# A change to a kernel

A Trainium2 kernel in Tile for eight cores. Each change is traced through the code before it is run; then its result is given, and at the end why.

## The inputs

From the reference program:

~~~python
D_MODEL = 1024
BATCH = 1
SEQ = 128
DEPTH = 1
DEC_BATCH = 1
DEC_SEQ = 256
PAST_LEN = 128
GRID_W = 64
D_MIX = D_MODEL
D_RNN = D_MIX // 2
D_FOURIER = D_MIX - D_RNN
RNN_HEADS = 8
RNN_HEAD_DIM = D_RNN // RNN_HEADS
CONV_W = 4
CONV_LEFT = 2
RG_C = 8.0
FOURIER_GROUPS = 4
FOURIER_GROUP_DIM = D_FOURIER // FOURIER_GROUPS
D_IN = 2 * D_RNN + D_FOURIER
N_GROUPS = 4
EXPERTS_PER_GROUP = 4
N_EXPERTS = N_GROUPS * EXPERTS_PER_GROUP
TOP_K = 2
D_EXPERT = D_MODEL // 2
ALPHA = (2.0 * DEPTH) ** 0.25
BETA = (8.0 * DEPTH) ** -0.25
LN_EPS = 1e-5
N_MOD = 6
kernel_name = "hybrid_rglru_fnet_hmoe_flow_step"
~~~

The reference program's inputs, by name, type and shape, before any split over the cores:

~~~text
x_prompt: bfloat16 [1, 128, 1024]
x_sample: bfloat16 [1, 256, 1024]
state_rglru: bfloat16 [1, 1, 2, 512]
c: bfloat16 [1, 1024]
c_ctx: bfloat16 [1024]
ln_in_g: bfloat16 [1024]
ln_in_b: bfloat16 [1024]
w_ada: bfloat16 [1, 1024, 6144]
b_ada: bfloat16 [1, 6144]
w_in: bfloat16 [1, 1024, 1536]
conv_w: bfloat16 [1, 4, 512]
conv_b: bfloat16 [1, 512]
rg_wa: bfloat16 [1, 2, 8, 64, 64]
rg_ba: bfloat16 [1, 2, 512]
rg_wi: bfloat16 [1, 2, 8, 64, 64]
rg_bi: bfloat16 [1, 2, 512]
rg_lam: bfloat16 [1, 2, 512]
fn_w: bfloat16 [1, 4, 128, 128]
fn_b: bfloat16 [1, 512]
w_out: bfloat16 [1, 1024, 1024]
ln1_g: bfloat16 [1, 1024]
ln1_b: bfloat16 [1, 1024]
router_g_w: bfloat16 [1, 1024, 4]
router_g_b: bfloat16 [1, 4]
router_e_w: bfloat16 [1, 1024, 16]
router_e_b: bfloat16 [1, 16]
ex_w_gate: bfloat16 [1, 16, 1024, 512]
ex_w_up: bfloat16 [1, 16, 1024, 512]
ex_w_down: bfloat16 [1, 16, 512, 1024]
ln2_g: bfloat16 [1, 1024]
ln2_b: bfloat16 [1, 1024]
~~~

## The kernel

This version passes the check below. Parts that the changes do not touch are left out, as marked.

~~~python
import numpy as np
import concourse.bass as bass
from concourse import mybir
A = mybir.AluOpType
AF = mybir.ActivationFunctionType
X = mybir.AxisListType.X
BF, F32, F16, I32, U32 = (mybir.dt.bfloat16, mybir.dt.float32, mybir.dt.float16,
                          mybir.dt.int32, mybir.dt.uint32)
GROUPS = [list(range(8))]
ALPHA = float(2.0 ** 0.25)
EPS = 1e-5
CAP = 112
def input_shard_spec():
    ax = ("core_a", "core_b", "hbm")
    return {
        "c": (None, ax), "c_ctx": (ax,), "state_rglru": (None, None, None, ax),
        "w_ada": (None, ax, None), "conv_w": (None, None, ax), "conv_b": (None, ax),
        "rg_wa": (None, None, ax, None, None), "rg_ba": (None, None, ax),
        "rg_wi": (None, None, ax, None, None), "rg_bi": (None, None, ax),
        "rg_lam": (None, None, ax),
        "fn_w": (None, ("core_a", "core_b"), None, "hbm"), "fn_b": (None, ax),
        "ex_w_gate": (None, ax, None, None), "ex_w_up": (None, ax, None, None),
        "ex_w_down": (None, ax, None, None),
    }
def _pos_embed():
    n, d = 256, 1024
    r = np.repeat(np.arange(4, dtype=np.float32), 64)
    col = np.tile(np.arange(64, dtype=np.float32), 4)
    q = d // 4
    freqs = (1.0 / (np.float32(10000.0) ** (np.arange(q, dtype=np.float32) / np.float32(q)))).astype(np.float32)
    ar, ac = r[:, None] * freqs[None], col[:, None] * freqs[None]
    return np.concatenate([np.sin(ar), np.cos(ar), np.sin(ac), np.cos(ac)], -1).astype(np.float32)
def _tables():
# ... lines 34 to 46 left out
    def dft(n):
        k = np.arange(n, dtype=np.float64)
        ang = 2 * np.pi * ((k[:, None] * k[None]) % n) / n
        return np.cos(ang) / np.sqrt(n), np.sin(ang) / np.sqrt(n)
    c1, s1 = dft(128)
    c2, s2 = dft(256)
    iota = np.tile(1 + np.arange(128)[None], (128, 1))
# ... lines 54 to 57 left out
    return ptab, sel, cst, np.concatenate([np.eye(128), np.tile(np.eye(64), (2, 2))], 1).astype(np.float16)
def kernel(tc, ins, outs):
    nc = tc.nc
    V, S, P, T, SP = nc.vector, nc.scalar, nc.gpsimd, nc.tensor, nc.sync
# ... lines 62 to 70 left out
    def after(ins_, *deps):
        for d in deps:
            tc.add_manual_dep(ins_.ins, d.name if hasattr(d, "name") else d.ins.name,
                              mybir.DependencyInfo(mybir.DependencyClass.Sync, mybir.DependencyReason.DATA),
                              reason="release")
        return ins_
    with tc.sbuf_pool(name="p", bufs=1) as pool, tc.psum_pool(name="ps", bufs=8) as pp:
        def sb(shape, dt, name, tag=None):
            return pool.tile(shape, dt, name=name, tag=tag or name)
        def ps(dt=F32, name="b"):
            return pp.tile([128, 512 if dt == F32 else 1024], dt, name=name, tag="b")
# ... lines 82 to 88 left out
        with tc.collective(replica_groups=GROUPS, sems=14,
                           shared_outs=[m1r[:], m2r[:], mixr[:], hall[:], cmb[:], y2r[:], fin[:]]) as cc:
            left = list(cc.sems)
            def exchange(out, in_, **kw):
                s = left.pop(0)
                inc = cc.remote_dma_broadcast_einops(out, in_, remote_sem=s, **kw)
                sent = cc.last_trigger
                cc.wait_inc(s, inc, acquire=[out])
                return sent
            ET = mybir.EngineType
# ... lines 99 to 102 left out
def body(nc, tc, ins, outs, sb, ps, after, exchange, off, tabs, bufs):
    V, S, P, T, SP = nc.vector, nc.scalar, nc.gpsimd, nc.tensor, nc.sync
    ptab_d, sel_d, cst_d, eye_d, ncst = tabs
    m1r, m2r, mixr, hall, cmb, y2r, fin = bufs
    def flat(t):
        return t[:].rearrange("p k q -> p (k q)")
    def bc(ap2, n):
        return ap2.unsqueeze(2).to_broadcast([ap2.shape[0], ap2.shape[1], n])
    def bk(ap2, n=8):
        return ap2.unsqueeze(1).to_broadcast([128, n, 48])
# ... lines 113 to 120 left out
    prm2 = sb([8, 128], BF, "prm2")
    prm3 = sb([25, 128], BF, "prm3")
    wi = sb([128, 8, 256], BF, "wi")
    wi_d = ins["w_in"][0].rearrange("(k p) f -> p k f", p=128)
    S.dma_start(out=cT[:, 1:2], in_=ins["c"][0].rearrange("(p f) -> p f", f=1))
    S.dma_start(out=lam[:], in_=ins["rg_lam"][0].rearrange("d (c f) -> (d c) f", f=1))
# ... lines 127 to 133 left out
    P.dma_start(out=eye2[:], in_=eye_d[:])
    def prm_load(E, t_, nm, i):
        src = ins[nm][:] if len(ins[nm].shape) == 1 else ins[nm][0]
        n = src.shape[0] // 128
        return E.dma_start(out=t_[i:i + n, :], in_=src.rearrange("(k p) -> k p", p=128))
# ... lines 139 to 142 left out
        P.dma_start(out=prm2[3:7, 64 * h:64 * h + 64], in_=ins["conv_w"][0])
# ... lines 144 to 150 left out
    SP.dma_start(out=wi[:, :, 0:64], in_=wi_d[:, :, bass.ds(spid * 64 + 512, 64)])
    eyeb = sb([128, 128], BF, "eyeb")
    onesw = sb([128, 128], BF, "onesw")
    ones16 = sb([128, 128], F16, "ones16")
# ... lines 155 to 157 left out
    wr = sb([128, 8, 24], F32, "wr")
    rb = sb([1, 24], F32, "rb")
    one1 = sb([1, 48], F32, "one1")
    io16u = sb([48, 16], U32, "io16u")
# ... lines 162 to 170 left out
    V.memset(one1[:], 1.0)
    V.memset(rb[:], -1e30)
    V.memset(wr[:], 0.0)
    V.memset(epst[:], EPS)
    def load_table(func):
        S.activation(dmy[:], dmy[:], func)
    def keep_warm(n, rhs=None):
        pw_ = ps(name="warmps")
        for _ in range(n):
            T.matmul(pw_[:, 0:512], lhsT=warm[:, 0:128], rhs=(rhs or warm)[:], start=True, stop=True)
    W = 386
    wabf = sb([128, 2, 128], BF, "wabf")
    pad = sb([128, W + 3], F16, "pad")
    mixb = sb([128, 8, 50], F16, "mixb")
    init = sb([128, 1], F32, "init")
# ... lines 186 to 190 left out
    junk = sb([128, 1024], BF, "junk")
    rstd = sb([128, 3], F32, "rstd")
    ce = sb([128, 2], F32, "ce")
    cs = sb([128, 2], F16, "cs")
# ... lines 195 to 197 left out
    xT = sb([128, 8, 384], F16, "xT")
    S.activation(ce[:], cT[:], AF.Exp, scale=-1.0)
    V.tensor_scalar(out=sp[:, 0:1], in0=lam[:], scalar1=-1.0, scalar2=None, op0=A.mult)
    V.tensor_tensor(out=sp[:, 1:2], in0=sp[:, 0:1], in1=lam[:], op=A.max)
    V.tensor_scalar(out=ce[:], in0=ce[:], scalar1=1.0, scalar2=None, op0=A.add)
    S.activation(sp[:, 2:3], sp[:, 1:2], AF.Exp, scale=-1.0)
    V.reciprocal(ce[:], ce[:])
    V.tensor_tensor(out=cs[:], in0=cT[:], in1=ce[:], op=A.mult)
    V.tensor_scalar(out=sp[:, 3:4], in0=sp[:, 2:3], scalar1=1.0, scalar2=None, op0=A.add)
# ... lines 207 to 217 left out
    m1s = sb([128, 32], F32, "m1s")
    S.activation(m1s[:], pm[:, 0:32], AF.Copy)
    S.activation(eyeb[:], eye[:], AF.Copy)
    P.memset(wabf[:], 0.0)
    P.memset(pad[:], 0.0)
    mod1_sent = exchange(m1r[:], m1s[:], repeat="R p f -> S p R f")
    def load(o_, i_):
        return after(SP.dma_start(out=o_, in_=i_), mod1_sent)
# ... lines 226 to 229 left out
    pt = ps(BF, "pt")
    prmT = sb([128, 104], F32, "prmT")
    keep_warm(2)
    tq = [ps(F16, "tq%d" % h) for h in range(2)]
    tq2 = [ps(BF, "tq2%d" % h) for h in range(2)]
    for j in range(2):
# ... lines 236 to 241 left out
        V.tensor_scalar(out=nmb[:, j:j + 1], in0=xsum[:, j, 0:1], scalar1=xsum[:, j, 1:2], scalar2=-1.0 / 32768, op0=A.add, op1=A.mult)
        S.activation(junk[:], xh[:, j], AF.Square, bias=nmb[:, j:j + 1], scale=1.0 / 32, accum_out=mv[:, j, 1:2])
        if j == 0:
            T.transpose(pt[:, 0:64], prm[:], eyeb[0:64, 0:64])
            S.activation(prmT[:, 0:64], pt[:, 0:64], AF.Copy)
            keep_warm(2)
    for k in range(8):
        T.transpose(tq2[k > 4][:, 128 * k:128 * k + 128], xs[:, 2, 128 * k:128 * k + 128], eyeb[:])
    def vec(i):
        c_ = 8 * i + (48 if i > 1 else 0)
        return prmT[:, c_:c_ + 8]
    badaT = prmT[:, 16:64]
    m1 = sb([128, 16, 2], F32, "m1")
    G1 = sb([128, 8, 2], F32, "G1")
    B1 = sb([128, 8, 2], F32, "B1")
    GB = sb([128, 8, 2, 2], F16, "GB")
    V.tensor_reduce(out=m1[:].rearrange("p b c -> p (b c)"), in_=m1r[:].rearrange("p r f -> p f r"), axis=X, op=A.add)
    V.tensor_tensor(out=m1[:], in0=m1[:], in1=bc(badaT[:, 0:16], 2), op=A.add)
    V.scalar_tensor_tensor(out=G1[:], in0=m1[:, 8:16], scalar=1.0, in1=bc(vec(0), 2), op0=A.add, op1=A.mult)
    P.tensor_scalar(out=GB[:, :, :, 0], in0=G1[:], scalar1=-1.0, scalar2=None, op0=A.mult)
    P.tensor_scalar(out=m1[:, 8:16], in0=m1[:, 8:16], scalar1=1.0, scalar2=None, op0=A.add)
    P.tensor_tensor(out=B1[:], in0=m1[:, 8:16], in1=bc(vec(1), 2), op=A.mult)
    P.tensor_tensor(out=GB[:, :, :, 1], in0=B1[:], in1=m1[:, 0:8], op=A.add)
    P.tensor_scalar(out=stc[:, 0:2, 0], in0=nmb[:], scalar1=-32.0, scalar2=None, op0=A.mult)
    T.transpose(pt[:, 96:104], prm2[:], eyeb[0:8, 0:8])
    for h in range(2):
        V.bn_stats(out=st6[:, h], in_=xs[:, 2, 512 * h:512 * h + 512])
    V.bn_aggr(out=mv[:, 2], in_=st6[:])
    def scaled(k, c_):
        t_ = slice(0, 256) if c_ else slice(256, 384)
        i_ = tq[k // 4][:, 256 * (k % 4):256 * (k % 4) + 256] if c_ else tq2[k > 4][:, 128 * k:128 * k + 128]
        if k < (4 if c_ else 5):
            S.activation(xT[:, k, t_], i_, AF.Copy, scale=G1[:, k, c_:c_ + 1])
        else:
            V.tensor_scalar(out=xT[:, k, t_], in0=i_, scalar1=G1[:, k, c_:c_ + 1], scalar2=None, op0=A.mult)
    R = sb([3, 384], F16, "R")
    rbc = sb([128, 384], F32, "rbc")
    pick = sb([3, 128], F16, "pick")
    rowc = sb([128, 2, 4], F16, "rowc")
    rows = sb([2, 2, 2, 128], F16, "rows")
    prb, pst, prt = ps(name="prb"), ps(F16, "pst"), [ps(F16, "prt%d" % h) for h in range(2)]
    prow, u1s, u1p = [ps(name="prow%d" % h) for h in range(2)], ps(name="u1s"), ps(name="u1p")
    P.tensor_copy(out=pick[:], in_=eye[0:3, 2:3].to_broadcast([3, 128]))
    keep_warm(3)
    def bias_rows(p_):
        for k in range(8):
            T.matmul(prow[p_][:, 0:4], lhsT=wi[:, k, 128 * p_:128 * p_ + 128], rhs=GB[:, k].rearrange("p c i -> p (c i)"), start=(k == 0), stop=(k == 7))
    def bias_turn(p_):
        for c_ in range(2):
            T.transpose(prt[p_][0:2, 128 * c_:128 * c_ + 128], rowc[:, p_, 2 * c_:2 * c_ + 2], eye[:])
    def u1(o_, t_, ks, first):
        for i, k in enumerate(ks):
            T.matmul(o_, lhsT=wi[:, k, 0:128], rhs=xT[:, k, t_], start=(first and i == 0), stop=False)
    bias_rows(0)
    for k in range(3):
        scaled(k, 1)
    S.activation(prmT[:, 96:104], pt[:, 96:104], AF.Copy)
    S.activation(rowc[:, 0], prow[0][:, 0:4], AF.Copy)
    S.activation(rstd[:], mv[:, :, 1], AF.Abs_reciprocal_sqrt, bias=epst[:])
    scaled(4, 1)
    V.tensor_copy(out=stc[:, 2, 0:1], in_=mv[:, 2, 0:1])
    scaled(5, 1)
    V.scalar_tensor_tensor(out=stc[:, :, 1], in0=mv[:, :, 1], scalar=EPS, in1=rstd[:], op0=A.add, op1=A.mult)
    V.tensor_copy(out=stc[:, :, 2], in_=rstd[:])
    scaled(3, 1)
    scaled(6, 1)
# ... lines 308 to 310 left out
    scaled(0, 0)
    S.activation(rows[:, 0].rearrange("p b c -> p (b c)"), prt[0][0:2, 0:256], AF.Copy)
    for k in range(1, 5):
        scaled(k, 0)
# ... lines 315 to 317 left out
    V.tensor_copy(out=R[:], in_=pst[0:3, 0:384])
    u1(u1s[:, 0:256], slice(0, 256), (2, 6, 3, 7), False)
    T.matmul(prb[:, 0:384], lhsT=pick[:], rhs=R[:], start=True, stop=True)
    for k in range(5, 8):
        scaled(k, 0)
    V.tensor_copy(out=rbc[:], in_=prb[:, 0:384])
    T.matmul(u1s[:, 0:256], lhsT=rows[:, 0, 1], rhs=R[0:2, 0:256], start=False, stop=True)
    u1(u1p[:, 0:128], slice(256, 384), (0, 5, 1, 6, 2, 7, 3, 4), True)
    T.matmul(u1p[:, 0:128], lhsT=rows[:, 0, 0], rhs=R[0:2, 256:384], start=False, stop=True)
    S.activation(rowc[:, 1], prow[1][:, 0:4], AF.Copy)
    bias_turn(1)
    load_table(AF.Exp)
    S.activation(rows[:, 1].rearrange("p b c -> p (b c)"), prt[1][0:2, 0:256], AF.Copy)
    diag = sb([128, 4, 128], F16, "diag")
    hb = sb([128, 2], F32, "hb")
    al = sb([128, 4, 8], F32, "al")
    fnw = sb([128, 64], BF, "fnw")
    cst = sb([128, ncst], F16, "cst")
    sel = sb([128, 3, 48], F16, "sel")
    wrb = sb([128, 8, 20], BF, "wrb")
    rbb = sb([1, 20], BF, "rbb")
    b2row = sb([128, 512], BF, "b2row")
    wo = sb([128, 8, 1024], BF, "wo")
    load(wa[:, 2048:4096], ins["w_ada"][0, :, 2048:4096])
    load(wa[:, 4096:6144], ins["w_ada"][0, :, 4096:6144])
    load(fnw[:], ins["fn_w"][0, 0])
    load(sel[:], sel_d[bass.ds(spid, 1)].rearrange("a p j q -> p (a j) q"))
    load(cst[:], cst_d[:])
    for i, nm in enumerate(("ln1_g", "ln1_b", "ln2_g")):
        prm_load(SP, prm3, nm, 8 * i)
    for h in range(2):
        SP.dma_start(out=prm3[24:25, 64 * h:64 * h + 64], in_=ins["fn_b"][0:1])
    for o_, i_ in ((rbb[:, 0:4], ins["router_g_b"][0:1]), (rbb[:, 4:20], ins["router_e_b"][0:1])):
        load(o_, i_)
    def load_wo(r0, dep):
        for h in range(2):
            after(SP.dma_start(out=wo[64 * h:64 * h + 64, r0:r0 + 2, :],
                               in_=ins["w_out"][0, 512 * h + 64 * r0:512 * h + 64 * r0 + 128].rearrange("(r p) d -> p r d", p=64)), dep)
    for r0 in (0, 2):
        load_wo(r0, mod1_sent)
    def C(nm):
        return cst[:, off[nm][0]:off[nm][1]]
    P.tensor_tensor(out=diag[64:128], in0=eye2[64:128, 128:256].unsqueeze(1).to_broadcast([64, 4, 128]), in1=bc(prmT[64:128, 99:103], 128), op=A.mult)
    P.tensor_scalar(out=hb[:], in0=prmT[:, 96:98], scalar1=0.5, scalar2=None, op0=A.mult)
    P.memset(mixb[:, :, 48:50], 0.0)
    eyeh = sb([128, 128], F16, "eyeh")
    P.tensor_scalar(out=eyeh[:], in0=eye[:], scalar1=0.5, scalar2=None, op0=A.mult)
    yG16 = sb([128, 8, 64], F16, "yG16")
    yo = sb([128, 8, 64], F16, "yo")
    B2h = sb([128, 8, 64], F16, "B2h")
    sq = sb([128, 8, 64], BF, "sqa")
    sqb = sb([128, 8, 64], BF, "sqb")
    for t_ in (yG16, yo, B2h, sq, sqb):
        P.memset(t_[:, :, 48:64], 0.0)
    P.memset(init[64:128], 0.0)
    P.tensor_copy(out=init[0:64], in_=prmT[0:64, 98:99])
    c0 = float(np.sqrt(2.0 / np.pi))
    gz = sb([64, W], F16, "gz")
    gt = sb([64, W], F32, "gt")
    gr = pad[0:64, 2:2 + W]
    xc = sb([128, W], F16, "xc")
    xcr = sb([128, W], F16, "xcr")
    tr, aa, th, ti, q, bt = (sb([128, W], F32, n) for n in ("tr", "aa", "th", "ti", "q", "bt"))
    ab = sb([128, 128], F16, "ab")
    xfT = sb([128, 384], F16, "xfT")
    fa = sb([128, 3, 128], F16, "fa")
    hh = sb([128, W], F16, "hh")
    m2s = sb([128, 64], F32, "m2s")
    pr, pi, u2, pm2, pab = ps(name="pr"), ps(name="pi"), ps(name="u2"), ps(name="pm2"), ps(name="pab")
    P.tensor_scalar(out=al[:, 0:2].rearrange("p a k -> p (a k)"), in0=prmT[:, 0:16], scalar1=ALPHA, scalar2=None, op0=A.mult)
    selr = sb([128, 2, 3, 48], F16, "selr")
    nr = sb([128, 3], F32, "nr")
    P.tensor_scalar(out=mv[:, 0:2, 0], in0=nmb[:], scalar1=-32.0, scalar2=None, op0=A.mult)
    P.tensor_tensor(out=nr[:], in0=mv[:, :, 0], in1=rstd[:], op=A.mult)
    P.tensor_scalar(out=nr[:], in0=nr[:], scalar1=-1.0, scalar2=None, op0=A.mult)
    P.tensor_tensor(out=selr[:, 0], in0=sel[:], in1=bc(rstd[:], 48), op=A.mult)
    P.tensor_tensor(out=selr[:, 1], in0=sel[:], in1=bc(nr[:], 48), op=A.mult)
    def gelu_arg(i, t_):
        if i == 0:
            V.tensor_tensor(out=gz[:, t_], in0=gr[:, t_], in1=gr[:, t_], op=A.mult)
        elif i == 1:
            V.tensor_scalar(out=gz[:, t_], in0=gz[:, t_], scalar1=0.044715 * c0, scalar2=c0, op0=A.mult, op1=A.add)
        else:
            V.tensor_tensor(out=gz[:, t_], in0=gz[:, t_], in1=gr[:, t_], op=A.mult)
    ts_, tp_ = slice(0, 256), slice(256, W)
    pcs, pcp = ps(name="pcs"), ps(name="pcp")
    V.tensor_tensor(out=pad[:, 2:258], in0=u1s[:, 0:256], in1=rbc[:, 0:256], op=A.mult)
    gelu_arg(0, ts_)
    gelu_arg(1, ts_)
    V.tensor_tensor(out=pad[:, 260:388], in0=u1p[:, 0:128], in1=rbc[:, 256:384], op=A.mult)
    gelu_arg(2, ts_)
    for i in range(3):
        gelu_arg(i, tp_)
    V.tensor_scalar(out=sp[:, 3:4], in0=sp[:, 3:4], scalar1=-1.0, scalar2=1e-30, op0=A.add, op1=A.add)
    V.reciprocal(sp[:, 3:4], sp[:, 3:4])
    V.tensor_scalar(out=sp[:, 4:5], in0=sp[:, 4:5], scalar1=1e-30, scalar2=sp[:, 2:3], op0=A.add, op1=A.mult)
    for pc, t_ in ((pcs, ts_), (pcp, tp_)):
        for t in range(4):
            T.matmul(pc[:, t_], lhsT=diag[64:128, t], rhs=pad[64:128, t_.start + t:t_.stop + t], start=(t == 0), stop=(t == 3))
        S.activation(xc[:, t_], pc[:, t_], AF.Identity, bias=prmT[:, 103:104])
    S.activation(gt[:], gz[:], AF.Tanh)
    def modulation2(b0, b1):
        for b in range(b0, b1):
            T.matmul(pm2[:, 2 * b - 32:2 * b - 30], lhsT=wa[:, 128 * b:128 * b + 128], rhs=cs[:], start=True, stop=True)
    modulation2(16, 26)
    keep_warm(1)
    for g, o_ in ((1, pi), (0, pr)):
        T.matmul(o_[0:64, 0:W], lhsT=wabf[0:64, g, 0:64], rhs=xc[0:64], start=True, stop=True)
        T.matmul(o_[64:128, 0:W], lhsT=wabf[64:128, g, 64:128], rhs=xc[64:128, ::-1], start=True, stop=True)
    modulation2(26, 48)
    V.tensor_scalar(out=xcr[0:64], in0=xc[0:64], scalar1=0.5, scalar2=None, op0=A.mult)
    V.tensor_tensor(out=sp[:, 4:5], in0=sp[:, 4:5], in1=sp[:, 3:4], op=A.mult)
    V.tensor_scalar(out=xcr[64:128], in0=xc[64:128, ::-1], scalar1=0.5, scalar2=None, op0=A.mult)
    V.tensor_scalar(out=sp[:, 5:6], in0=sp[:, 0:1], scalar1=0.0, scalar2=sp[:, 4:5], op0=A.max, op1=A.add)
    V.tensor_scalar(out=sp[:, 6:7], in0=sp[:, 5:6], scalar1=-4.0, scalar2=None, op0=A.mult)
    V.tensor_scalar(out=sp[:, 7:8], in0=sp[:, 5:6], scalar1=4.0, scalar2=None, op0=A.mult)
    m4sp, p4sp = sp[:, 6:7], sp[:, 7:8]
    m2_done = V.tensor_copy(out=m2s[:], in_=pm2[:, 0:64])
    mod2_sent = exchange(m2r[:], m2s[:], repeat="R p f -> S p R f")
    for r0 in (4, 6):
        load_wo(r0, m2_done)
    S.activation(ti[:], pi[:, 0:W], AF.Tanh, bias=hb[:, 1:2], scale=0.5)
    S.activation(tr[:], pr[:, 0:W], AF.Tanh, bias=hb[:, 0:1], scale=0.5)
    S.activation(aa[:], tr[:], AF.Exp, bias=m4sp, scale=m4sp)
    S.activation(th[:], tr[:], AF.Tanh, bias=p4sp, scale=p4sp)
    load_table(AF.Sqrt)
    T.matmul(pab[:, 0:64], lhsT=C("c1"), rhs=fnw[:], start=True, stop=True)
    T.matmul(pab[:, 64:128], lhsT=C("ns1"), rhs=fnw[:], start=True, stop=True)
    for c_, t0, t1 in ((1, 0, 256), (0, 256, 384)):
        for k in range(8):
            T.matmul(u2[:, t0:t1], lhsT=wi[:, k, 128:256], rhs=xT[:, k, t0:t1], start=(k == 0), stop=False)
        T.matmul(u2[:, t0:t1], lhsT=rows[:, 1, c_], rhs=R[0:2, t0:t1], start=False, stop=True)
    keep_warm(2)
    pt3 = ps(BF, "pt3")
    T.transpose(pt3[:, 0:25], prm3[:], eyeb[0:25, 0:25])
    V.scalar_tensor_tensor(out=bt[:], in0=ti[:], scalar=1.0, in1=xcr[:], op0=A.add, op1=A.mult)
    V.memset(bt[0:64, 256:258], 0.0)
    V.tensor_copy(out=bt[64:128, 128:130], in_=prmT[64:128, 98:99].to_broadcast([64, 2]))
    V.tensor_copy(out=ab[:], in_=pab[:, 0:128])
    V.tensor_tensor(out=q[:], in0=aa[:], in1=aa[:], op=A.mult)
    V.memset(aa[0:64, 256:258], 0.0)
    V.memset(aa[64:128, 128:130], 0.0)
    V.tensor_copy(out=xfT[:], in_=u2[:, 0:384])
    V.scalar_tensor_tensor(out=q[:], in0=q[:], scalar=1.0, in1=th[:], op0=A.add, op1=A.mult)
    V.memset(q[64:128, 128:130], 1.0)
    S.activation(q[:], q[:], AF.Sqrt)
    pf, py, ph, po = ps(name="pf"), ps(name="py"), ps(name="ph"), ps(name="po")
    for j in range(3):
        T.matmul(pf[:, 128 * j:128 * j + 128], lhsT=xfT[:, 128 * j:128 * j + 128], rhs=ab[:], start=True, stop=True)
    V.tensor_copy(out=prmT[:, 64:89], in_=pt3[:, 0:25])
    V.tensor_tensor(out=fa[:], in0=pf[:, 0:384].rearrange("p (j f) -> p j f", j=3), in1=bc(rstd[:], 128), op=A.mult)
    V.tensor_tensor(out=bt[:], in0=bt[:], in1=q[:], op=A.mult)
    m2 = sb([128, 4, 8, 2], F32, "m2")
    G2 = sb([128, 8, 2], F32, "G2")
    B2 = sb([128, 8, 2], F32, "B2")
    ma = sb([128, 7, 64], F32, "ma")
    P.tensor_tensor(out=ma[:, 0:4], in0=m2r[:, 0:4], in1=m2r[:, 4:8], op=A.add)
    P.tensor_tensor(out=ma[:, 4:6], in0=ma[:, 0:2], in1=ma[:, 2:4], op=A.add)
    P.tensor_tensor(out=ma[:, 6], in0=ma[:, 4], in1=ma[:, 5], op=A.add)
    P.tensor_tensor(out=m2[:].rearrange("p m k c -> p (m k) c"), in0=ma[:, 6].rearrange("p (b c) -> p b c", c=2), in1=bc(badaT[:, 16:48], 2), op=A.add)
    def expand(E, src_, d):
        E.tensor_copy(out=d[:, :, 0:32], in_=src_[:, :, 1:2].to_broadcast([128, 8, 32]))
        E.tensor_copy(out=d[:, :, 32:48], in_=src_[:, :, 0:1].to_broadcast([128, 8, 16]))
    g1e, G2e, B2e = (sb([128, 8, 48], F32, n_) for n_ in ("g1e", "G2e", "B2e"))
    P.tensor_scalar(out=al[:, 2:4].rearrange("p a k -> p (a k)"), in0=prmT[:, 64:80], scalar1=ALPHA, scalar2=None, op0=A.mult)
    expand(P, m2[:, 0], g1e)
    P.tensor_copy(out=rb[:, 0:4], in_=rbb[:, 0:4])
    P.tensor_copy(out=rb[:, 8:24], in_=rbb[:, 4:20])
    P.tensor_scalar(out=m2[:, 2], in0=m2[:, 2], scalar1=1.0, scalar2=None, op0=A.add)
    P.tensor_tensor(out=G2[:], in0=m2[:, 2], in1=bc(vec(2), 2), op=A.mult)
    P.tensor_tensor(out=B2[:], in0=m2[:, 2], in1=bc(vec(3), 2), op=A.mult)
    P.tensor_tensor(out=B2[:], in0=B2[:], in1=m2[:, 1], op=A.add)
    expand(P, G2[:], G2e)
    expand(P, B2[:], B2h)
    V.tensor_tensor_scan(hh[:], aa[:], bt[:], init[:], A.mult, A.add)
    gate_done = V.scalar_tensor_tensor(out=gt[:], in0=gt[:], scalar=1.0, in1=gr, op0=A.add, op1=A.mult)
    def residual_in(k0, k1):
        for k in range(k0, k1):
            for j in range(3):
                lhs = (xh[:, j] if j < 2 else xs[:, 2])[:, 128 * k:128 * k + 128]
                T.matmul(po[:, 48 * k:48 * k + 48], lhsT=lhs, rhs=selr[:, 0, j], start=(j == 0), stop=False)
                T.matmul(po[:, 48 * k:48 * k + 48], lhsT=onesf[:], rhs=selr[:, 1, j], start=False, stop=(j == 2))
    residual_in(0, 4)
    for j in range(2):
        T.matmul(py[64:128, 0:256], lhsT=fa[:, j, 0:64], rhs=C("c2")[:, 256 * j:256 * j + 256], start=(j == 0), stop=False)
        T.matmul(py[64:128, 0:256], lhsT=fa[:, j, 64:128], rhs=C("s2")[:, 256 * j:256 * j + 256], start=False, stop=(j == 1))
    T.matmul(py[64:128, 256:384], lhsT=fa[:, 2, 0:64], rhs=C("c1"), start=True, stop=False)
    T.matmul(py[64:128, 256:384], lhsT=fa[:, 2, 64:128], rhs=C("s1"), start=False, stop=True)
    for j in range(3):
        S.activation(mixb[64:128, :, 16 * j:16 * j + 16], py[64:128, 128 * j:128 * j + 128].rearrange("c (s q) -> c s q", q=16),
                     AF.Identity, bias=prmT[64:128, 88:89])
    for p_, t_ in ((slice(0, 64), 385), (slice(64, 128), 127)):
        S.activation(mixb[p_, :, 48:49], hh[p_, t_:t_ + 1].unsqueeze(1).to_broadcast([64, 8, 1]), AF.Copy)
    load_table(AF.Abs_reciprocal_sqrt)
    residual_in(4, 8)
    T.matmul(ph[0:64, 0:W], lhsT=eyeh[:, 0:64], rhs=hh[:], start=True, stop=False)
    T.matmul(ph[0:64, 0:W], lhsT=eyeh[:, 64:128], rhs=hh[:, ::-1], start=False, stop=True)
    V.tensor_tensor(out=mixb[0:64, :, 0:32].rearrange("c s (j q) -> c j s q", q=16), in0=ph[0:64, 0:256].rearrange("c (j s q) -> c j s q", j=2, q=16),
                    in1=gt[:, 0:256].rearrange("c (j s q) -> c j s q", j=2, q=16), op=A.mult)
    V.tensor_tensor(out=mixb[0:64, :, 32:48], in0=ph[0:64, 258:386].rearrange("c (s q) -> c s q", q=16),
                    in1=gt[:, 258:386].rearrange("c (s q) -> c s q", q=16), op=A.mult)
    mix_sent = exchange(mixr[:], mixb[:], rearrange="R p S f -> S p R f")
    xr1 = sb([128, 8, 48], F32, "xr1")
    V.tensor_tensor(out=xr1[:], in0=po[:, 0:384].rearrange("p (k q) -> p k q", q=48), in1=bc(al[:, 0], 48), op=A.mult)
    V.tensor_tensor(out=xr1[:], in0=xr1[:], in1=bc(al[:, 1], 48), op=A.add)
    wg = sb([128, 2, 8, 512], BF, "wg")
    wu = sb([128, 2, 8, 512], BF, "wu")
    def bulk(e, which, h, *deps):
        if which == "d":
            d = SP.dma_start(out=wd[:, e, 2 * h:2 * h + 2], in_=ins["ex_w_down"][0, e].rearrange("(k p) f -> p k f", p=128)[:, 2 * h:2 * h + 2])
        else:
            t_, nm = (wg, "ex_w_gate") if which == "g" else (wu, "ex_w_up")
            d = SP.dma_start(out=t_[:, e, 4 * h:4 * h + 4], in_=ins[nm][0, e].rearrange("(k p) f -> p k f", p=128)[:, 4 * h:4 * h + 4])
        return after(d, *deps)
    po_out = [ps(name="po_out%d" % h) for h in range(2)]
    y1 = sb([128, 8, 48], F32, "y1")
    y16 = sb([128, 8, 48], F16, "y16a")
    HALF = (slice(0, 4), slice(4, 8))
    for o_, i_ in ((wrb[:, :, 0:4], ins["router_g_w"][0].rearrange("(k p) e -> p k e", p=128)),
                   (wrb[:, :, 4:20], ins["router_e_w"][0].rearrange("(k p) e -> p k e", p=128))):
        after(SP.dma_start(out=o_, in_=i_), gate_done)
    for w_ in ("g", "u"):
        for h in range(2):
            bulk(0, w_, h, gate_done)
    pmu, pl0, ptb = ps(name="pmu"), ps(name="pl0"), ps(F16, "ptb")
    keep_warm(5)
    for k in range(8):
        T.transpose(ptb[64 * (k // 4):64 * (k // 4) + 64, 128 * (k % 4):128 * (k % 4) + 128], B2h[:, k], eye[:])
    expand(P, B2[:], B2e)
    P.tensor_scalar(out=io16u[:], in0=C("iota")[0:48, 0:16], scalar1=-1.0, scalar2=None, op0=A.add)
    P.tensor_copy(out=wr[:, :, 0:4], in_=wrb[:, :, 0:4])
    P.tensor_copy(out=wr[:, :, 8:24], in_=wrb[:, :, 4:20])
    for h, hs in enumerate(HALF):
        for m in range(4 * h, 4 * h + 4):
            for r in range(8):
                T.matmul(po_out[h][:, 48 * (m % 4):48 * (m % 4) + 48], lhsT=wo[:, r, 128 * m:128 * m + 128], rhs=mixr[:, r, 0:48], start=(r == 0), stop=(r == 7))
        V.tensor_tensor(out=y1[:, hs], in0=po_out[h][:, 0:192].rearrange("p (k q) -> p k q", q=48), in1=g1e[:, hs], op=A.mult)
        V.tensor_tensor(out=y16[:, hs], in0=y1[:, hs], in1=xr1[:, hs], op=A.add)
    for E, hs in zip((P, V), HALF):
        E.tensor_tensor(out=y1[:, hs], in0=y1[:, hs], in1=xr1[:, hs], op=A.add)
    B2t = sb([128, 512], F16, "B2t")
    L0 = sb([48, 24], F32, "L0")
    def token_root(sq_, r_):
        pvt = ps(name="pvt")
        for h in range(2):
            for k in range(8):
                T.matmul(pvt[64 * h:64 * h + 64, 0:1], lhsT=sq_[:, k], rhs=onesw[:, 0:1], start=(k == 0), stop=(k == 7))
        S.activation(r_[:], pvt[:, 0:1], AF.Abs_reciprocal_sqrt, bias=epst[:])
    yG = sb([128, 8, 48], F32, "yG")
    r1t = sb([128, 1], F32, "r1t")
    r1 = sb([128, 48], F32, "r1")
    for k in range(4):
        T.matmul(pmu[:, 0:48], lhsT=ones16[:], rhs=y16[:, k], start=(k == 0), stop=False)
    for k in range(4, 8):
        T.matmul(pmu[:, 0:48], lhsT=ones16[:], rhs=y16[:, k], start=False, stop=(k == 7))
    S.activation(B2t[:], ptb[:, 0:512], AF.Copy)
    T.matmul(pl0[0:48, 0:24], lhsT=one1[:], rhs=rb[:], start=True, stop=False)
    for k in range(8):
        T.matmul(pl0[0:48, 0:24], lhsT=B2e[:, k], rhs=wr[:, k], start=False, stop=(k == 7))
    for hs in HALF:
        V.tensor_tensor(out=y1[:, hs], in0=y1[:, hs], in1=bk(pmu[:, 0:48], 4), op=A.subtract)
        S.activation(sq[:, hs, 0:48], y1[:, hs], AF.Square)
    for hs in HALF:
        V.tensor_tensor(out=yG[:, hs], in0=y1[:, hs], in1=G2e[:, hs], op=A.mult)
        S.activation(yG16[:, hs, 0:48], yG[:, hs], AF.Copy)
    token_root(sq, r1t)
    S.activation(L0[:], pl0[0:48, 0:24], AF.Copy)
    pl = ps(name="pl")
    for k in range(4):
        T.matmul(pl[0:48, 0:24], lhsT=yG[:, k], rhs=wr[:, k], start=(k == 0), stop=False)
    for k in range(4, 8):
        T.matmul(pl[0:48, 0:24], lhsT=yG[:, k], rhs=wr[:, k], start=False, stop=(k == 7))
    htk = sb([128, 512], BF, "htk")
    LL = sb([48, 24], F32, "LL")
    ptk = ps(F16, "ptk")
    for k in range(8):
        T.transpose(ptk[64 * (k // 4):64 * (k // 4) + 64, 128 * (k % 4):128 * (k % 4) + 128], yG16[:, k], eye[:])
    dr1 = sb([48, 48], F16, "dr1")
    pv = ps(name="pv")
    P.tensor_scalar(out=dr1[:], in0=eye[0:48, 0:48], scalar1=r1t[0:48], scalar2=None, op0=A.mult)
    T.matmul(pv[:, 0:48], lhsT=onesf[0:48], rhs=dr1[:], start=True, stop=True)
    load_table(AF.Exp)
    S.activation(r1[:], pv[:, 0:48], AF.Copy)
    V.scalar_tensor_tensor(out=LL[:], in0=pl[0:48, 0:24], scalar=r1t[0:48], in1=L0[:], op0=A.mult, op1=A.add)
    V.scalar_tensor_tensor(out=htk[:], in0=ptk[:, 0:512], scalar=r1t[:], in1=B2t[:], op0=A.mult, op1=A.add)
    for h in range(2):
        exchange(hall[:, :, 512 * h:512 * h + 512], htk[64 * h:64 * h + 48], repeat="R (j p) f -> S (R p) j f", sizes=dict(j=3, p=16))
    keep_warm(11)
    y2x = sb([128, 8, 384], BF, "y2x", "xh")
    P.memset(y2x[:].rearrange("p m t -> p (m t)"), 0.0)
    gm, em = sb([48, 8], F32, "gm"), sb([48, 8], F32, "em")
    gi, ei = sb([48, 8], U32, "gi"), sb([48, 8], U32, "ei")
    rt = sb([48, 8], F32, "rt")
    out_g = sb([48, 4], F32, "out_g")
    EL = sb([48, 4, 4], F32, "EL")
    ex4 = sb([48, 4], F32, "ex4")
    eo = sb([48, 2, 16], F32, "eo")
    comb = sb([48, 16], F32, "comb")
    GL, LE, EF = LL[:, 0:8], LL[:, 8:24], EL[:].rearrange("t g j -> t (g j)")
    V.max(gm[:], GL)
    V.max_index(gi[:], gm[:], GL)
    V.tensor_scalar(out=rt[:, 0:1], in0=gm[:, 0:1], scalar1=-1.0, scalar2=None, op0=A.mult)
    V.tensor_tensor(out=out_g[:], in0=io16u[:, 0:4], in1=gi[:, 0:1].to_broadcast([48, 4]), op=A.not_equal)
    S.activation(ex4[:], GL[:, 0:4], AF.Exp, bias=rt[:, 0:1], accum_out=rt[:, 1:2])
    V.scalar_tensor_tensor(out=EL[:], in0=out_g[:].unsqueeze(2).to_broadcast([48, 4, 4]), scalar=-1e30, in1=LE.rearrange("t (g j) -> t g j", g=4), op0=A.mult, op1=A.add)
    V.max(em[:], EF)
    V.tensor_tensor(out=rt[:, 3:4], in0=em[:, 1:2], in1=em[:, 0:1], op=A.subtract)
    S.activation(rt[:, 4:5], rt[:, 3:4], AF.Exp)
    V.max_index(ei[:], em[:], EF)
    for i in range(2):
        V.tensor_tensor(out=eo[:, i], in0=io16u[:], in1=ei[:, i:i + 1].to_broadcast([48, 16]), op=A.is_equal)
    V.tensor_scalar(out=rt[:, 5:6], in0=rt[:, 4:5], scalar1=1.0, scalar2=rt[:, 1:2], op0=A.add, op1=A.mult)
    V.scalar_tensor_tensor(out=eo[:, 0], in0=eo[:, 1], scalar=rt[:, 4:5], in1=eo[:, 0], op0=A.mult, op1=A.add)
    V.reciprocal(rt[:, 6:7], rt[:, 5:6])
    comb_done = V.tensor_scalar(out=comb[:], in0=eo[:, 0], scalar1=rt[:, 6:7], scalar2=None, op0=A.mult)
    exchange(cmb[:], comb[:], rearrange="R (j p) (S e) -> S (R p) j e", sizes=dict(j=3, p=16))
    pz = ps(F16, "pz")
    stt = sb([128, 8], F16, "stt")
    V.tensor_copy(out=stt[:], in_=mixr[:, :, 48])
    T.transpose(pz[0:8, 0:128], stt[:], eye[:])
    wd = sb([128, 2, 4, 1024], BF, "wd", "wo")
    selk = sb([128, 3, 2], BF, "selk")
    V.tensor_scalar(out=selk[:], in0=cmb[:], scalar1=0.0, scalar2=None, op0=A.is_gt)
    bulk(0, "d", 0, comb_done)
    bulk(0, "d", 1, comb_done)
    for w_ in ("g", "u", "d"):
        for h in range(2):
            bulk(1, w_, h, comb_done)
    for h in range(2):
        load(b2row[64 * h:64 * h + 64], ins["ln2_b"][0, 512 * h:512 * h + 512].partition_broadcast(64))
    pk, pn = ps(name="pk"), ps(name="pn")
    for j in range(3):
        for jj in range(j):
            T.matmul(pk[:, 2 * j:2 * j + 2], lhsT=onesb[:], rhs=selk[:, jj], start=(jj == 0), stop=False)
        T.matmul(pk[:, 2 * j:2 * j + 2], lhsT=C("tri"), rhs=selk[:, j], start=(j == 0), stop=True)
    for j in range(3):
        T.matmul(pn[:, 0:2], lhsT=onesb[:], rhs=selk[:, j], start=(j == 0), stop=(j == 2))
    pos = sb([128, 3, 2], F32, "pos")
    V.tensor_tensor(out=pos[:], in0=pk[:, 0:6].rearrange("p (j e) -> p j e", e=2), in1=selk[:], op=A.mult)
    cnti = sb([1, 2], I32, "cnti")
    def one_hot(cp, sfx, scaled, E=V):
        nm_ = ("ow" if scaled else "oh") + sfx
        t_ = [sb([128, 2, CAP], BF, nm_ + str(j), None if sfx else (("q", "bt", "aa") if scaled else ("tr", "th", "ti"))[j]) for j in range(3)]
        for j in range(3):
            for e in range(2):
                kw = dict(scalar2=cmb[:, j, e:e + 1], op1=A.mult) if scaled else dict(scalar2=None)
                E.tensor_scalar(out=t_[j][:, e], in0=C("iota")[:, 0:CAP], scalar1=cp[:, j, e:e + 1], op0=A.is_equal, **kw)
        return t_
    def gather_tokens(oh):
        xg = sb([128, 8, 2, CAP], BF, "xg", "xs")
        px = [ps(name="px%d" % k) for k in range(8)]
        def gather(k, j):
            T.matmul(px[k][:, 0:2 * CAP], lhsT=hall[:, j, 128 * k:128 * k + 128], rhs=oh[j][:].rearrange("p e s -> p (e s)"), start=(j == 0), stop=(j == 2))
        for k in range(4):
            gather(k, 0)
        for k in range(8):
            for j in range(1 if k < 4 else 0, 3):
                gather(k, j)
# ... lines 676 to 678 left out
            else:
                S.activation(o_, px[k][:, 0:2 * CAP], AF.Copy)
        return xg
    def down(ye, hid, e, h):
        pd = ps(name="pd")
        for f in range(4):
            T.matmul(pd[0:CAP, :], lhsT=hid[:, f], rhs=wd[:, e, f, 512 * h:512 * h + 512], start=(f == 0), stop=(f == 3))
        if h:
            S.activation(ye[:, e, 512:1024], pd[0:CAP, :], AF.Copy)
        else:
            V.tensor_copy(out=ye[:, e, 0:512], in_=pd[0:CAP, :])
    def experts(xg, ow, sink):
        owT = sb([CAP, 2, 384], BF, "owT")
        ye = sb([CAP, 2, 1024], BF, "ye", "wi")
        for e in range(2):
            hid = sb([128, 4, CAP], BF, "hid%d" % e)
            for f in range(4):
# ... lines 696 to 700 left out
                tg = sb([128, 2, CAP], F32, "tg%d%d" % (e, f), "tg%d" % (f % 2))
                S.activation(tg[:, 0], pg[:, 0:CAP], AF.Tanh, scale=0.5)
                V.scalar_tensor_tensor(out=tg[:, 1], in0=tg[:, 0], scalar=1.0, in1=pg[:, 0:CAP], op0=A.add, op1=A.mult)
                V.scalar_tensor_tensor(out=hid[:, f], in0=tg[:, 1], scalar=0.5, in1=pu[:, 0:CAP], op0=A.mult, op1=A.mult)
            pw = ps(BF, "pw")
            for j in range(3):
                T.transpose(pw[0:CAP, 128 * j:128 * j + 128], ow[j][:, e], eyeb[:])
            V.tensor_copy(out=owT[:, e].rearrange("p (s j q) -> p j s q", s=8, j=3), in_=pw[0:CAP, 0:384].rearrange("p (j s q) -> p j s q", j=3, s=8))
            if e == 0:
# ... lines 710 to 712 left out
        def back(m, e):
            if e == 0:
                p2.append(ps(name="p2"))
            T.matmul(p2[m][:, 0:384], lhsT=ye[:, e, 128 * m:128 * m + 128], rhs=owT[:, e], start=(e == 0), stop=(e == 1))
            if e:
                sink(m, p2[m])
# ... lines 719 to 729 left out
    def overflow_chunk(cp):
# ... lines 731 to 733 left out
        for k in range(8):
            px = ps(name="px")
            for j in range(3):
                T.matmul(px[:, 0:2 * CAP], lhsT=hall[:, j, 128 * k:128 * k + 128], rhs=ohx[j][:].rearrange("p e s -> p (e s)"), start=(j == 0), stop=(j == 2))
            S.activation(xg[:, k].rearrange("p e s -> p (e s)"), px[:, 0:2 * CAP], AF.Copy)
        owT = sb([CAP, 2, 384], BF, "owTx")
        ye = sb([CAP, 2, 1024], BF, "yex")
# ... lines 741 to 743 left out
        for e in range(2):
            pg, pu = ps(name="pg"), ps(name="pu")
            for o_, w_ in ((pg, wg), (pu, wu)):
                for k in range(8):
                    T.matmul(o_[0:CAP, :], lhsT=xg[:, k, e], rhs=w_[:, e, k], start=(k == 0), stop=(k == 7))
            S.activation(tgx[:, 0], pg[0:CAP, :], AF.Tanh, scale=0.5)
            S.activation(tgx[:, 2], pg[0:CAP, :], AF.Copy)
            S.activation(tgx[:, 3], pu[0:CAP, :], AF.Copy)
            V.scalar_tensor_tensor(out=tgx[:, 1], in0=tgx[:, 0], scalar=1.0, in1=tgx[:, 2], op0=A.add, op1=A.mult)
            V.scalar_tensor_tensor(out=hidt[:], in0=tgx[:, 1], scalar=0.5, in1=tgx[:, 3], op0=A.mult, op1=A.mult)
            ph_ = ps(BF, "phx")
            for f in range(4):
                T.transpose(ph_[:, CAP * f:CAP * f + CAP], hidt[:, 128 * f:128 * f + 128], eyeb[0:CAP, 0:CAP])
            S.activation(hid[:].rearrange("p f s -> p (f s)"), ph_[:, 0:4 * CAP], AF.Copy)
            pw = ps(BF, "pw")
            for j in range(3):
                T.transpose(pw[0:CAP, 128 * j:128 * j + 128], owx[j][:, e], eyeb[:])
            for j in range(3):
                S.activation(owT[:, e].rearrange("p (s j q) -> p j s q", s=8, j=3)[:, j], pw[0:CAP, 128 * j:128 * j + 128].rearrange("p (s q) -> p s q", s=8), AF.Copy)
            for h in range(2):
                pd = ps(name="pd")
                for f in range(4):
                    T.matmul(pd[0:CAP, :], lhsT=hid[:, f], rhs=wd[:, e, f, 512 * h:512 * h + 512], start=(f == 0), stop=(f == 3))
                S.activation(ye[:, e, 512 * h:512 * h + 512], pd[0:CAP, :], AF.Copy)
        for m in range(8):
            p2 = ps(name="p2")
# ... lines 770 to 773 left out
            for t_, g_ in ((slice(0, 32), 1), (slice(32, 48), 0)):
                S.activation(yt[:, :, t_], i_[:, :, t_], AF.Copy, scale=m2[:, 3, m, g_:g_ + 1])
            V.tensor_tensor(out=x_, in0=x_, in1=yt[:], op=A.add)
    oh = one_hot(pos, "", False)
    V.tensor_reduce(out=cnti[:, 0:1], in_=pn[0:1, 0:2], axis=X, op=A.max)
    sto = sb([8, 128], BF, "sto")
    V.tensor_copy(out=sto[:], in_=pz[0:8, 0:128])
# ... lines 781 to 785 left out
        V.tensor_copy(out=cp[:], in_=pos[:])
# ... lines 787 to 790 left out
    def send(m, p2):
        def part(m_):
            return y2s[:, m_ // 2, :, m_ % 2, :], y2x[:, m_].rearrange("p (s q) -> p s q", s=8)
        def add(E, m_):
            o_, x_ = part(m_)
            E.tensor_tensor(out=o_, in0=o_, in1=x_, op=A.add)
        def pair(h):
            exchange(y2r[:, h].rearrange("p r m q -> p r (m q)"), y2s[:, h].rearrange("p r m q -> p r (m q)"), rearrange="R p S f -> S p R f")
# ... lines 799 to 803 left out
        for t_, g_ in ((slice(0, 32), 1), (slice(32, 48), 0)):
            if m in (1, 3, 5, 6):
                S.activation(o[:, :, t_], i[:, :, t_], AF.Copy, scale=m2[:, 3, m, g_:g_ + 1])
            else:
                V.scalar_tensor_tensor(out=o[:, :, t_], in0=i[:, :, t_], scalar=m2[:, 3, m, g_:g_ + 1], in1=x[:, :, t_], op0=A.mult, op1=A.add)
# ... lines 809 to 820 left out
    P.tensor_tensor(out=xr2[:], in0=y1[:], in1=bk(r1[:]), op=A.mult)
    P.tensor_tensor(out=xr2[:], in0=xr2[:], in1=bc(al[:, 2], 48), op=A.mult)
    P.tensor_tensor(out=xr2h[:], in0=xr2[:], in1=bc(al[:, 3], 48), op=A.add)
    experts(xg, ow, send)
    load_table(AF.Abs_reciprocal_sqrt)
# ... lines 826 to 831 left out
    def to_mean(rhs, ones, **kw):
        T.matmul(pmu2[:, 0:48], lhsT=ones[:], rhs=rhs, **kw)
    for k in (6, 7):
        to_mean(xr2h[:, k], ones16, start=(k == 6), stop=False)
    def parts_sum(h):
        o_ = pq[max(h - 1, 0)][:, 96 * (h == 1):96 * (h == 1) + 96]
        T.matmul(o_, lhsT=eye[:], rhs=xf_[:, 96 * h:96 * h + 96], start=True, stop=False)
        for r in range(8):
            T.matmul(o_, lhsT=eyeb[:], rhs=y2r[:, h, r].rearrange("p m q -> p (m q)"), start=False, stop=(r == 7))
    groups = ((0, slice(0, 4)), (1, slice(4, 6)), (2, slice(6, 8)))
    def cols(g):
        return pq[g][:, 0:96 if g else 192].rearrange("p (k q) -> p k q", q=48)
# ... lines 844 to 846 left out
    V.tensor_copy(out=yb[:, 0:4], in_=cols(0))
    parts_sum(2)
    V.tensor_copy(out=yb[:, 4:6], in_=cols(1))
# ... lines 850 to 855 left out
    keep_warm(3)
    S.activation(mu2[:], pmu2[:, 0:48], AF.Copy)
    for g, hs in groups:
        V.tensor_tensor(out=yc[:, hs], in0=cols(g), in1=bk(mu2[:], hs.stop - hs.start), op=A.subtract)
        if g != 1:
            S.activation(sqb[:, hs if g == 0 else HALF[1], 0:48], yc[:, hs if g == 0 else HALF[1]], AF.Square)
    for hs in HALF:
        V.tensor_tensor(out=yo[:, hs, 0:48], in0=yc[:, hs], in1=bc(vec(4)[:, hs], 48), op=A.mult)
    pot = ps(F16, "pot")
    for k in range(4):
        T.transpose(pot[0:64, 128 * k:128 * k + 128], yo[:, k], eye[:])
    token_root(sqb, r2t)
    for k in range(4):
        T.transpose(pot[64:128, 128 * k:128 * k + 128], yo[:, 4 + k], eye[:])
# ... lines 870 to 872 left out
        V.scalar_tensor_tensor(out=otk[:, cs_], in0=pot[:, cs_], scalar=r2t[:], in1=b2row[:, cs_], op0=A.mult, op1=A.add)
# ... lines 874 to 879 left out
~~~

## The check

Each version is built for the chip and then run in the instruction-level simulator with its race detector on. The run must end, and the outputs must be finite and agree with the reference within bounds. A version can fail by a data race, a semaphore race, a deadlock, NaN or inf, wrong values, a read of memory that it has not written, or a refusal by the build. The simulator fills memory that was never written with NaN and refuses most reads of bytes that still belong to an earlier tile. Tile gives a tile its slot at its first write; tiles of one tag take their slots in the order in which the code first writes them, while other ready work may be reordered; a deadlock over slots is found when the kernel is built. The race detector takes semaphore waits and drains, with what follows from them, as order. Queue order serves between TensorE's matmuls and transposes, except in the row-tile case below; on another engine it does not order a compute instruction's write after an earlier compute instruction's read, whatever the distance. It also counts as data races, when nothing orders them, two engines on one PSUM bank and 32-partition quadrant, reads included; two matmuls from different row tiles of one tiling mode into one bank and quadrant; and two Pool instructions in which different Q7 cores both read or both write the same 16 partitions, the cores being counted from each operand's start partition. A wait on an engine's compute instruction covers its earlier compute instructions. Most reads of SBUF or PSUM bytes last written under another tensor's name are refused, padding included.

## Change 1, to the kernel above

~~~diff
--- before.py
+++ after.py
@@ -402,9 +402,9 @@
     ts_, tp_ = slice(0, 256), slice(256, W)
     pcs, pcp = ps(name="pcs"), ps(name="pcp")
     V.tensor_tensor(out=pad[:, 2:258], in0=u1s[:, 0:256], in1=rbc[:, 0:256], op=A.mult)
+    V.tensor_tensor(out=pad[:, 260:388], in0=u1p[:, 0:128], in1=rbc[:, 256:384], op=A.mult)
     gelu_arg(0, ts_)
     gelu_arg(1, ts_)
-    V.tensor_tensor(out=pad[:, 260:388], in0=u1p[:, 0:128], in1=rbc[:, 256:384], op=A.mult)
     gelu_arg(2, ts_)
     for i in range(3):
         gelu_arg(i, tp_)
@@ -443,34 +443,38 @@
     load_table(AF.Sqrt)
     T.matmul(pab[:, 0:64], lhsT=C("c1"), rhs=fnw[:], start=True, stop=True)
     T.matmul(pab[:, 64:128], lhsT=C("ns1"), rhs=fnw[:], start=True, stop=True)
+    pt3 = ps(BF, "pt3")
+    T.transpose(pt3[:, 0:25], prm3[:], eyeb[0:25, 0:25])
     for c_, t0, t1 in ((1, 0, 256), (0, 256, 384)):
         for k in range(8):
             T.matmul(u2[:, t0:t1], lhsT=wi[:, k, 128:256], rhs=xT[:, k, t0:t1], start=(k == 0), stop=False)
         T.matmul(u2[:, t0:t1], lhsT=rows[:, 1, c_], rhs=R[0:2, t0:t1], start=False, stop=True)
     keep_warm(2)
-    pt3 = ps(BF, "pt3")
-    T.transpose(pt3[:, 0:25], prm3[:], eyeb[0:25, 0:25])
     V.scalar_tensor_tensor(out=bt[:], in0=ti[:], scalar=1.0, in1=xcr[:], op0=A.add, op1=A.mult)
     V.memset(bt[0:64, 256:258], 0.0)
     V.tensor_copy(out=bt[64:128, 128:130], in_=prmT[64:128, 98:99].to_broadcast([64, 2]))
+    V.tensor_copy(out=prmT[:, 64:89], in_=pt3[:, 0:25])
     V.tensor_copy(out=ab[:], in_=pab[:, 0:128])
     V.tensor_tensor(out=q[:], in0=aa[:], in1=aa[:], op=A.mult)
     V.memset(aa[0:64, 256:258], 0.0)
     V.memset(aa[64:128, 128:130], 0.0)
-    V.tensor_copy(out=xfT[:], in_=u2[:, 0:384])
     V.scalar_tensor_tensor(out=q[:], in0=q[:], scalar=1.0, in1=th[:], op0=A.add, op1=A.mult)
     V.memset(q[64:128, 128:130], 1.0)
+    V.tensor_copy(out=xfT[:], in_=u2[:, 0:384])
     S.activation(q[:], q[:], AF.Sqrt)
     pf, py, ph, po = ps(name="pf"), ps(name="py"), ps(name="ph"), ps(name="po")
     for j in range(3):
         T.matmul(pf[:, 128 * j:128 * j + 128], lhsT=xfT[:, 128 * j:128 * j + 128], rhs=ab[:], start=True, stop=True)
-    V.tensor_copy(out=prmT[:, 64:89], in_=pt3[:, 0:25])
-    V.tensor_tensor(out=fa[:], in0=pf[:, 0:384].rearrange("p (j f) -> p j f", j=3), in1=bc(rstd[:], 128), op=A.mult)
+    for j in range(3):
+        S.activation(fa[:, j], pf[:, 128 * j:128 * j + 128], AF.Copy, scale=rstd[:, j:j + 1])
     V.tensor_tensor(out=bt[:], in0=bt[:], in1=q[:], op=A.mult)
     m2 = sb([128, 4, 8, 2], F32, "m2")
     G2 = sb([128, 8, 2], F32, "G2")
     B2 = sb([128, 8, 2], F32, "B2")
     ma = sb([128, 7, 64], F32, "ma")
+    P.tensor_copy(out=rb[:, 0:4], in_=rbb[:, 0:4])
+    P.tensor_copy(out=rb[:, 8:24], in_=rbb[:, 4:20])
+    P.tensor_scalar(out=al[:, 2:4].rearrange("p a k -> p (a k)"), in0=prmT[:, 64:80], scalar1=ALPHA, scalar2=None, op0=A.mult)
     P.tensor_tensor(out=ma[:, 0:4], in0=m2r[:, 0:4], in1=m2r[:, 4:8], op=A.add)
     P.tensor_tensor(out=ma[:, 4:6], in0=ma[:, 0:2], in1=ma[:, 2:4], op=A.add)
     P.tensor_tensor(out=ma[:, 6], in0=ma[:, 4], in1=ma[:, 5], op=A.add)
@@ -479,16 +483,11 @@
         E.tensor_copy(out=d[:, :, 0:32], in_=src_[:, :, 1:2].to_broadcast([128, 8, 32]))
         E.tensor_copy(out=d[:, :, 32:48], in_=src_[:, :, 0:1].to_broadcast([128, 8, 16]))
     g1e, G2e, B2e = (sb([128, 8, 48], F32, n_) for n_ in ("g1e", "G2e", "B2e"))
-    P.tensor_scalar(out=al[:, 2:4].rearrange("p a k -> p (a k)"), in0=prmT[:, 64:80], scalar1=ALPHA, scalar2=None, op0=A.mult)
     expand(P, m2[:, 0], g1e)
-    P.tensor_copy(out=rb[:, 0:4], in_=rbb[:, 0:4])
-    P.tensor_copy(out=rb[:, 8:24], in_=rbb[:, 4:20])
     P.tensor_scalar(out=m2[:, 2], in0=m2[:, 2], scalar1=1.0, scalar2=None, op0=A.add)
     P.tensor_tensor(out=G2[:], in0=m2[:, 2], in1=bc(vec(2), 2), op=A.mult)
     P.tensor_tensor(out=B2[:], in0=m2[:, 2], in1=bc(vec(3), 2), op=A.mult)
     P.tensor_tensor(out=B2[:], in0=B2[:], in1=m2[:, 1], op=A.add)
-    expand(P, G2[:], G2e)
-    expand(P, B2[:], B2h)
     V.tensor_tensor_scan(hh[:], aa[:], bt[:], init[:], A.mult, A.add)
     gate_done = V.scalar_tensor_tensor(out=gt[:], in0=gt[:], scalar=1.0, in1=gr, op0=A.add, op1=A.mult)
     def residual_in(k0, k1):
@@ -517,6 +516,8 @@
     V.tensor_tensor(out=mixb[0:64, :, 32:48], in0=ph[0:64, 258:386].rearrange("c (s q) -> c s q", q=16),
                     in1=gt[:, 258:386].rearrange("c (s q) -> c s q", q=16), op=A.mult)
     mix_sent = exchange(mixr[:], mixb[:], rearrange="R p S f -> S p R f")
+    expand(P, B2[:], B2h)
+    expand(P, G2[:], G2e)
     xr1 = sb([128, 8, 48], F32, "xr1")
     V.tensor_tensor(out=xr1[:], in0=po[:, 0:384].rearrange("p (k q) -> p k q", q=48), in1=bc(al[:, 0], 48), op=A.mult)
     V.tensor_tensor(out=xr1[:], in0=xr1[:], in1=bc(al[:, 1], 48), op=A.add)
@@ -580,11 +581,11 @@
     for hs in HALF:
         V.tensor_tensor(out=yG[:, hs], in0=y1[:, hs], in1=G2e[:, hs], op=A.mult)
         S.activation(yG16[:, hs, 0:48], yG[:, hs], AF.Copy)
-    token_root(sq, r1t)
-    S.activation(L0[:], pl0[0:48, 0:24], AF.Copy)
     pl = ps(name="pl")
     for k in range(4):
         T.matmul(pl[0:48, 0:24], lhsT=yG[:, k], rhs=wr[:, k], start=(k == 0), stop=False)
+    token_root(sq, r1t)
+    S.activation(L0[:], pl0[0:48, 0:24], AF.Copy)
     for k in range(4, 8):
         T.matmul(pl[0:48, 0:24], lhsT=yG[:, k], rhs=wr[:, k], start=False, stop=(k == 7))
     htk = sb([128, 512], BF, "htk")
~~~

### Trace

1. Hunks in order.
   - a: the `pad[:, 260:388]` multiply moves above `gelu_arg(0, ts_)`.
   - b: `pt3` and its transpose (PSUM tag "b", 8 slots) move ahead of the `u2` matmuls. The `prmT[:, 64:89]` copy moves up and the `xfT` copy moves down on Vector. `fa` becomes three ScalarE copies with scale `rstd[:, j:j+1]`. On Pool, the two `rb` copies and `al[:, 2:4]` move ahead of `ma`.
   - c: the `G2e` and `B2h` expands leave their place.
   - d: they return after the mixr exchange, `B2h` first.
   - e: the first four `pl` matmuls precede `token_root(sq, r1t)` and `L0`.

2. Hunk a. `gr = pad[0:64, 2:2 + W]`, so `ts_` = 0..256 reads pad columns 2..257, and the moved write covers 260..387. No bytes overlap. The `tp_` trips and the `pcp` matmuls come later in the code. Its inputs `u1p` and `rbc` are already complete. Columns 258 and 259 keep the zeros of `P.memset(pad[:], 0.0)`.

3. Does `pt3` read anything not yet written? It reads `prm3[:]`, 25 rows. `prm_load` fills rows 0..23 in three trips of 8, and the two fn_b loads fill row 24, halves 0..63 and 64..127. All stand earlier in the code. Those DMAs wait on SP behind loads that need `mod1_sent`, which precedes them. No wait leads back to the transpose.

4. Slots of tag "b". First writes around here now run pcs, pcp, pm2, warmps, pi, pr, pab, pt3, u2, warmps, pf, po, py, ph. With eight slots, pt3, u2 and pf follow tiles whose final reads are earlier in the code: pm2 ends at `m2_done`, pi and pr at the two Tanh. When pf is first written, pab, pt3 and u2 also have their Vector reads already written. Eight live tiles are never needed, so no slot cycle arises.

5. Does the early `prmT[:, 64:89]` copy hit a reader of the old data? The other writes are columns 0..63 and 96..103. Readers of 64..88 are `al[:, 2:4]` (64..79), `vec(2)` at 64, `vec(3)` at 72, `vec(4)` at 80, and the bias 88:89. All come after the copy in code order.

6. `xfT` after the `q` memset: Sqrt needs only `q`, while `pf` needs `xfT` and `ab`, all earlier on Vector. ScalarE then waits for `pf`; Vector's `bt*q` waits for Sqrt. The chain runs one way.

7. New `fa` copies. `fa[:, j]` and `pf[:, 128*j:128*j+128]` are both [128,128], with `rstd` column j per partition, the same product as before. ScalarE may read PSUM, the output is F16 in SBUF, and the scale is an fp32 [128,1] pointer. The Trainium skill's ScalarE activation page says copy is filler in every table set, so the Sqrt set serves it. Could copy 0 collide with matmul 2 in pf's bank? All three matmuls are traced before the copies, and Tile serializes a same-bank pair of engines within a tensor. The consumers are the py matmuls, later.

8. Pool moves. `rb[:, 0:4]` and `rb[:, 8:24]` follow `V.memset(rb[:], -1e30)` and the `rbb` loads; the only reader is the `pl0` matmul. Columns 4..7 keep -1e30. `al[:, 2:4]` has its `prmT` source from step 5. Every operand of these moved instructions starts at partition 0, so among them no Q7 core crosses into another's partitions.

9. Moved expands. `B2h[:, :, 48:64]` was zeroed earlier, and `expand(P, B2[:], B2h)` fills 0..47 before the `ptb` transposes read it. `G2e` is written before `yG` reads it. `B2` and `G2` have no write between the old and new places. If Pool stalls on the exchange, the exchange needs only `mixb`, and `mixb` needs neither expand. No loop is found. Parts of kernel are left out; the verdict does not rest on them.

10. Hunk e. The `pl` group opens with k=0..3, then pvt's sixteen matmuls run, then k=4..7. The worry is a `start` clearing pl's bits. The Trainium skill's PSUM page limits that clear to one bank and its written quadrants. pvt is a separate live tile, hence another bank. pl0 finished its group and is read by `L0` before `LL`. pl, pvt, ptk and pv come eight first writes after py, ph, warmps and ptb, all read earlier (`B2t` reads ptb). `r1t` and `L0` still precede `dr1` and `LL`.

11. Weighing: no fault survives. The riskiest new access is the ScalarE read of `pf` in three slices, closed by the three matmuls standing wholly before it with same-bank serialization. The forecast is a pass.

Verdict before the run: it passes the check (chance of passing: 92 in 100).

### Result

The version passed the check.

## Why change 1 passed

A near version produced NaN or inf:

~~~text
concourse.bass_interp.WorkerFailure: Worker process crashed during simulation: 1 (exit code 1), 2 (exit code 1), 3 (exit code 1), 4 (exit code 1), 5 (exit code 1), 6 (exit code 1), 7 (exit code 1), 8 (exit code 1)
Worker 1 raised bass_rust.NonfiniteError: ptb_694 has 49152 nan elements, 75%
(The other workers' errors are in this exception's `raised`, and on stderr.)
~~~

From that version to this one:

~~~diff
--- before.py
+++ after.py
@@ -517,4 +517,6 @@
                     in1=gt[:, 258:386].rearrange("c (s q) -> c s q", q=16), op=A.mult)
     mix_sent = exchange(mixr[:], mixb[:], rearrange="R p S f -> S p R f")
+    expand(P, B2[:], B2h)
+    expand(P, G2[:], G2e)
     xr1 = sb([128, 8, 48], F32, "xr1")
     V.tensor_tensor(out=xr1[:], in0=po[:, 0:384].rearrange("p (k q) -> p k q", q=48), in1=bc(al[:, 0], 48), op=A.mult)
@@ -543,6 +545,4 @@
     for k in range(8):
         T.transpose(ptb[64 * (k // 4):64 * (k // 4) + 64, 128 * (k % 4):128 * (k % 4) + 128], B2h[:, k], eye[:])
-    expand(P, B2[:], B2h)
-    expand(P, G2[:], G2e)
     expand(P, B2[:], B2e)
     P.tensor_scalar(out=io16u[:], in0=C("iota")[0:48, 0:16], scalar1=-1.0, scalar2=None, op0=A.add)
~~~

The place that could most easily break is the move of the two expands behind the mixr exchange, because Tensor later reads all 64 columns of `B2h[:, k]`. Columns 48 to 63 come from `P.memset(t_[:, :, 48:64], 0.0)`; columns 0 to 47 come only from `expand(P, B2[:], B2h)`. In this version that call still precedes, in code order, `T.transpose(ptb[...], B2h[:, k], eye[:])`, so Tile records a write-then-read dependency. `G2e` is likewise written before the `yG` multiplies. `B2` and `G2` are not rewritten between the old and new places.

The near version had both expands after those transposes. The transposes then read 48 of 64 columns that had never been written. The eight transposes fill 128 × 512 = 65536 elements of `ptb`; 48/64 of them is 49152, or 75%, exactly what "ptb_694 has 49152 nan elements, 75%" reports.

The deciding rule has two parts: dependencies follow the order in which accesses are traced, as the near run shows, and never-written memory holds NaN, as the check states. A pass in the simulator is not a run on a chip; the chip was not run.

The other moves keep their producers ahead as well: `pt3` before the `prmT` copy, `xfT` before `pf`, and all of `yG` before the early `pl` matmuls.

The trace in hindsight. One clause is false, harmlessly: step 10 says that `py`, `ph`, `warmps` and `ptb` were "all read earlier", but `keep_warm` only writes its `warmps` tile and nothing reads it, so that slot waits for the tile's last matmul and not for a read. Step 9 decided it: it named columns 48 to 63 as zeroed, 0 to 47 as filled by the expand, and placed both before the `ptb` transposes. The near version broke exactly that order. As a count, eight first writes back, step 10's names are right: `py`, `ph`, `warmps`, `ptb` for `pl`, `pvt`, `ptk`, `pv`. Step 9 notes left-out parts of kernel without resting on them. The result settles the doubt about slot cycles in step 4, which is found when the kernel is built, and, for the simulator only, those about a Pool stall in step 9 and about the shared bank of `pf` in step 7.

To carry over. When a change delays the producer of a tile that was only partly zeroed, check that the full write still stands before the first read in code order, counting the columns that the zeroing does not cover.
